# A change to a kernel

A Trainium2 kernel in raw Bass. Each change is traced through the code before it is run; then its result is given, and at the end why.

## The inputs

From the reference program:

~~~python
D_MODEL = 1024
BATCH = 1
SEQ = 1024
DEPTH = 2
D_MIX = D_MODEL
A_WIDTH = D_MIX // 2
A_GROUPS = 8
A_GDIM = A_WIDTH // A_GROUPS
CHUNK = 128
B_HEADS = 8
HEAD_DIM = (D_MIX - A_WIDTH) // B_HEADS
B_WIDTH = B_HEADS * HEAD_DIM
IDX_HEADS = 8
IDX_DIM = HEAD_DIM
TOPK_MAX = 256
Q_BLOCK = 128
ROPE_THETA = 10000.0
LN_EPS = 1e-5
ALPHA = (2.0 * DEPTH) ** 0.25
BETA = (8.0 * DEPTH) ** -0.25
SPLITS = (A_WIDTH, A_WIDTH, A_WIDTH, B_WIDTH, HEAD_DIM, HEAD_DIM, B_WIDTH,
          IDX_HEADS * IDX_DIM, IDX_DIM, IDX_HEADS)
D_IN = sum(SPLITS)
SPLIT_POINTS = tuple(int(p) for p in np.cumsum(SPLITS)[:-1])
DEPTH_2 = 1
GRID_W = 64
PLE_DIM = 256
ATT_HEADS = 8
ATT_KV_HEADS = 2
HEAD_DIM_2 = 128
DN_HEADS = 8
DN_DK = 128
DN_DV = 128
CONV_K = 5
CHUNK_2 = 64
EPS = 1e-6
ATT_W = ATT_HEADS * HEAD_DIM_2
KV_W = ATT_KV_HEADS * HEAD_DIM_2
DN_KW = DN_HEADS * DN_DK
DN_VW = DN_HEADS * DN_DV
_drawn_inputs = setup_inputs
def setup_inputs(seed=0):
    out = dict(first_inputs(seed))
    for name, value in second_inputs(seed + 1).items():
        if name != "x":
            out[name + "_2"] = value
    return out
def setup_inputs(seed=0):
    import zlib
    import numpy as np
    out = dict(_drawn_inputs(seed))
    spreads = {}
    factors = {'v_norm_g': 8.0,
     'v_norm_b': 8.0,
     'b_spatial': 8.0,
     'norm_pre_2': 2.885,
     'q_norm_2': 8.0,
     'k_norm_2': 8.0,
     'dn_norm_2': 21.26,
     'norm_post_2': 13.985,
     'ple_norm_2': 18.176}
    for name, (base, spread) in spreads.items():
        noise = np.random.default_rng([zlib.crc32(name.encode()), seed]).standard_normal(out[name].shape)
        drawn = base * np.exp(spread * noise) if base else spread * noise
        out[name] = __import__('jax').numpy.asarray(drawn.astype(out[name].dtype))
    for name, factor in factors.items():
        out[name] = (out[name] * factor).astype(out[name].dtype)
    return out
~~~

## The kernel

This version passes the check below. Parts that the changes do not touch are left out, as marked.

~~~python
from contextlib import ExitStack
import numpy as np
import concourse.bass as bass
from concourse import mybir
F32 = mybir.dt.float32
F32R = mybir.dt.float32r
I32 = mybir.dt.int32
U32 = mybir.dt.uint32
ALU = mybir.AluOpType
ACT = mybir.ActivationFunctionType
AX = mybir.AxisListType.X
P = 128
SEQ = 1024
D = 1024
NT = SEQ // P
KC = D // P
HALF = 512
# ... lines 18 to 21 left out
HEADS = 8
HD = 64
# ... lines 24 to 32 left out
SC_OFF = [0]
# ... lines 34 to 37 left out
QH, KVH = 8, 2
# ... lines 39 to 76 left out
class Core:
    def __init__(self, nc, t, keep):
        self.nc, self.t, self.keep, self.n = nc, t, keep, 0
        self.sems = []
        self.out_stored = [nc.alloc_semaphore(f"out_stored{i}") for i in range(3)]
        self.ps = keep.enter_context(nc.psum_tensor("psum", [P, 8, HALF], F32))
    def sem(self, name):
        self.n += 1
        self.sems.append(self.nc.alloc_semaphore(f"{name}_{self.n}"))
        return self.sems[-1]
    def recycle_semaphores(self):
        self.nc.all_engine_barrier()
        self.nc.clear_and_free_semaphores(self.sems)
        self.nc.all_engine_barrier()
        self.sems = []
    def sb(self, ctx, name, shape, dt=F32, side="left"):
        self.n += 1
        return ctx.enter_context(self.nc.sbuf_tensor(name, shape, dt, side=side))
class Layer:
    def __init__(self, k, ctx):
        l = k.layer
        self.qs = k.sb(ctx, f"qs_{l}", [P, HEADS, SEQ], F32R)
        self.ks = k.sb(ctx, f"ks_{l}", [P, 2, SEQ], F32R)
        self.val = k.sb(ctx, f"val_{l}", [P, NT, 2, HD])
        self.widx = k.sb(ctx, f"widx_{l}", [P, NT, HEADS])
        self.score = k.sb(ctx, f"score_{l}", [P, SC_OFF[-1]])
# ... lines 103 to 119 left out
class Conditioning:
    def __init__(self, k, jobs, wa, homes):
        self.k, self.jobs, self.bufs, self.acc, self.wa = k, jobs, len(wa), homes, wa
        self.pieces = KC * len(jobs)
        self.s_w = [k.sem(f"w_ada{i}") for i in range(len(wa))]
        self.s_zero, self.s_bias, self.s_acc, self.s_col, self.s_kept = (k.sem(n) for n in (
            "acc_zero", "bias_loaded", "accumulated", "mod_columns", "mod_kept"))
# ... lines 127 to 136 left out
        j, kc = divmod(r, KC)
# ... lines 138 to 144 left out
        j, kc = divmod(r, KC)
# ... lines 146 to 163 left out
class FirstTile:
    def __init__(self, k, ctx, l):
        self.k, self.l = k, l
        self.w_qi = k.sb(ctx, f"w_qi_{l}", [P, KC, HALF], side="right")
        self.w_sm = k.sb(ctx, f"w_sm_{l}", [P, KC, SMALL], side="right")
        self.x = k.sb(ctx, f"x_first_{l}", [P, D], side="right")
        self.hf = k.sb(ctx, f"hf_first_{l}", [P, KC, P], side="right")
        self.st = k.sb(ctx, f"st_first_{l}", [P, 2, 6], side="right")
        self.mv = k.sb(ctx, f"mv_first_{l}", [P, 2], side="right")
        self.rs = k.sb(ctx, f"rstd_first_{l}", [P, 1], side="right")
        self.power = k.sb(ctx, f"power_first_{l}", [P, 1], side="right")
        (self.s_x, self.s_w, self.s_st, self.s_mv, self.s_pow, self.s_rstd, self.s_xn, self.s_xT, self.s_hf) = (
            k.sem(n) for n in ("first_loaded", "first_w_loaded", "first_stats", "first_mean_var", "first_pow", "first_rstd",
                               "first_xn", "first_xT", "first_hT"))
    def load_x(self, sp, x_in):
        sp.dma_start(self.x[:, :], x_in[0:P, :]).then_inc(self.s_x, 16)
    def load_w(self, sp):
        w = self.k.t["w_in"][self.l].rearrange("(k p) n -> p k n", p=P)
        sp.dma_start(self.w_qi[:, :, :], w[:, :, QI0:KI0]).then_inc(self.s_w, 16)
        sp.dma_start(self.w_sm[:, :, 0:2 * HD], w[:, :, K0:ZB0]).then_inc(self.s_w, 16)
        sp.dma_start(self.w_sm[:, :, 2 * HD:], w[:, :, KI0:D_IN]).then_inc(self.s_w, 16)
# ... lines 185 to 190 left out
    def rstd(self, pool):
        pool.memset(self.power[:, :], -0.5).then_inc(self.s_pow, 1)
        pool.wait_ge(self.s_mv, 1)
        pool.tensor_scalar(self.rs[:, :], self.mv[:, 1:2], LN_EPS, None, ALU.add).then_inc(self.s_pow, 1)
        pool.wait_ge(self.s_pow, 2)
        pool.tensor_tensor(self.rs[:, :], self.rs[:, :], self.power[:, :], ALU.pow).then_inc(self.s_rstd, 1)
# ... lines 197 to 207 left out
        for kc in range(KC):
# ... lines 209 to 211 left out
class InputsAhead:
    def __init__(self, k, ctx):
        self.k = k
        self.w0 = k.sb(ctx, "fw0", [P, 2, KC, HALF], F32R, side="right")
        self.hs0 = k.sb(ctx, "fhs0", [P, 2, KC, P], F32R, side="right")
        self.x1 = k.sb(ctx, "fx1", [P, D], side="right")
        self.npre = k.sb(ctx, "npre", [P, KC], side="right")
        self.ss = k.sb(ctx, "fss_ahead", [P, 2], side="right")
        self.rs = k.sb(ctx, "frs_ahead", [P, 2], side="right")
        self.power = k.sb(ctx, "fpow_ahead", [P, 1], side="right")
        (self.s_np, self.s_sx, self.s_pow, self.s_rx, self.s_xn, self.s_xT, self.s_hf, self.s_hi, self.s_lo, self.s_st,
         self.s_whi, self.s_wlo) = (k.sem(n) for n in (
             "pre_norm_loaded", "ahead_squares", "ahead_pow", "ahead_rstd", "ahead_xn", "ahead_xT", "ahead_h_float",
             "ahead_h_hi", "ahead_h_lo", "ahead_h_stored", "ahead_w_hi", "ahead_w_lo"))
        self.s_x = [k.sem(f"ahead_x_loaded{i}") for i in range(2)]
        self.s_w = [k.sem(f"ahead_w_loaded{i}") for i in range(4)]
# ... lines 228 to 234 left out
    def load_x(self, sp, n):
        sp.dma_start(self.x[n][:, :], self.k.t["x2"][n * P:(n + 1) * P, :]).then_inc(self.s_x[n], 16)
    def load_w(self, sp, v):
        if v >= 4:
            sp.wait_ge(self.s_wlo, v - 3)
        sp.dma_start(self.raw[v % 4], self.k.t["w_in_2"][0, v * P:(v + 1) * P, AK0:AK0 + HALF]).then_inc(self.s_w[v % 4], 16)
# ... lines 241 to 247 left out
    def square(self, act, n):
        act.wait_ge(self.s_x[n], 16)
        if n:
            act.wait_ge(self.s_sx, n)
        act.activation(self.hf[:, :], self.x[n][:, :], ACT.Square, accum_out=self.ss[:, n:n + 1]).then_inc(self.s_sx, 1)
    def rstd(self, pool, n):
        if n == 0:
            pool.memset(self.power[:, :], -0.5).then_inc(self.s_pow, 1)
        pool.wait_ge(self.s_sx, n + 1)
        pool.tensor_scalar(self.rs[:, n:n + 1], self.ss[:, n:n + 1], 1.0 / D, EPS, ALU.mult, ALU.add).then_inc(self.s_pow, 1)
        pool.wait_ge(self.s_pow, n + 2)
        pool.tensor_tensor(self.rs[:, n:n + 1], self.rs[:, n:n + 1], self.power[:, :], ALU.pow).then_inc(self.s_rx, 1)
# ... lines 260 to 269 left out
        for kc in range(KC):
# ... lines 271 to 282 left out
def stage_conditioning(k, first):
    nc, t, ps = k.nc, k.t, k.ps
    with ExitStack() as ctx:
# ... lines 286 to 292 left out
        turns = k.sb(ctx, "turns", [P, 2, NT, HD // 2])
# ... lines 294 to 298 left out
        block = ctx.enter_context(nc.Block())
# ... lines 300 to 365 left out
def stage_index_inputs(k, l, x_in, h, first):
    nc, t, ps = k.nc, k.t, k.ps
    XB = 2
    with ExitStack() as ctx:
        xb = [first.x[:, :], h.score[:, 0:D]]
# ... lines 371 to 376 left out
        rstd = k.sb(ctx, f"rstd_{l}", [P, NT])
# ... lines 378 to 386 left out
        s_x = [k.sem(f"x_loaded{i}") for i in range(XB)]
# ... lines 388 to 390 left out
        s_hf, s_hi, s_lo = k.sem("hT_float"), k.sem("hT_hi"), k.sem("hT_lo")
# ... lines 392 to 398 left out
        block = ctx.enter_context(nc.Block())
# ... lines 400 to 571 left out
def stage_select(k, l, h, block):
# ... lines 573 to 584 left out
    with ExitStack() as ctx:
        ring = h.qs[:, :, :].rearrange("p r (x n) -> p r x n", x=2)
        RING, STAGING, LEAD, TMP = HEADS, 3, 2, 4
        PRE_RING, PRE, PRE_TILES, LAG = 4, KC, NT // 2, 5
        SLICES = len(CHUNKS) * KC
        pre = k.sb(ctx, f"prering_{l}", [P, PRE_RING, 2, HALF], F32R)
        stg = [k.sb(ctx, f"stg{i}_{l}", [P, HALF]) for i in range(STAGING)]
# ... lines 592 to 609 left out
        s_st = [k.sem(f"stored{i}") for i in range(TMP)]
        s_hi, s_lo, s_used, s_mm, s_ev, s_pre = (k.sem(n) for n in (
# ... lines 612 to 754 left out
        def _(pool):
# ... lines 756 to 770 left out
            def step(bits, i, found):
                r = i if bits is HI_BITS else len(HI_BITS) + i
                last = i == len(bits) - 1
                following = bits[i + 1:i + 3] + [0.0, 0.0]
# ... lines 775 to 883 left out
            dve.wait_ge(s_found, 1)
            dve.tensor_scalar(cand[:, OWN:NB].bitcast(I32), whigh[:, :], -1.0, 32768.0, ALU.mult, ALU.add)
            link(dve.tensor_scalar(kept[:, OWN:NB].bitcast(I32), wlow[:, :], -1.0, 0.5, ALU.mult, ALU.add))
            link(dve.tensor_tensor(cur[:, OWN:NB], cand[:, OWN:NB], kept[:, OWN:NB], ALU.bitwise_or))
            finish(range(OWN, NB))
        done = Store()
        done.s_mm, done.early, done.all = s_mm, PRE_TILES, NT * len(CHUNKS)
# ... lines 891 to 897 stand in the diff
    TILE = (1, 2, 3, 4, 5, 6, 7, 0)
    VT = NT // 2
    scale = float(HD ** -0.5)
    VALUE_SLOTS = 3
    ROWS = GH // 2 * P
    with ExitStack() as ctx:
        zb = [k.sb(ctx, f"zb{i}_{l}", [P, 4, P]) for i in range(2)]
        yb = [k.sb(ctx, f"yb{i}_{l}", [P, 4, P]) for i in range(2)]
        ya = [k.sb(ctx, f"ya{i}_{l}", [P, 4, P]) for i in range(VT)]
        free_bias = k.sb(ctx, f"free_bias_{l}", [P, FREE_BLOCKS * P])
        pm = [k.sb(ctx, f"pm{i}_{l}", [P, SEQ]) for i in range(PM)]
        pT = [k.sb(ctx, f"pT{i}_{l}", [P, NT, 2, GH // 2, P]) for i in range(2)]
        mx = k.sb(ctx, f"mx_{l}", [P, N])
        nm = k.sb(ctx, f"nm_{l}", [P, N])
        rs = k.sb(ctx, f"rs_{l}", [P, N])
        ri = k.sb(ctx, f"ri_{l}", [P, N])
        gq = [k.sb(ctx, f"gq{i}_{l}", [P, HALF]) for i in range(2)]
        sq = [k.sb(ctx, f"gsq{i}_{l}", [P, HEADS, 2, HD]) for i in range(2)]
        cosq = k.sb(ctx, f"gcos_{l}", [P, HEADS, 2, HD // 2])
        sinq = k.sb(ctx, f"gsin_{l}", [P, HEADS, 2, HD // 2])
# ... lines 918 to 927 stand in the diff
        power = k.sb(ctx, f"gpow_{l}", [P, VT])
        s_qk, s_msk, s_nm, s_exp, s_ri, s_T, s_pT, s_pv, s_km, s_zs, s_y, s_ch = (k.sem(n) for n in (
            "scores", "masked", "neg_max", "exps", "inverse_sums", "turned", "turned_kept", "values", "mix_kept",
            "z_times_values", "y_b", "dve_chain"))
        s_in, s_hi, s_lo, s_mv, s_rstd, s_vc, s_vg, s_vn, s_uz, s_wm, s_mix, s_pow = (k.sem(n) for n in (
            "inputs", "q_hi", "q_lo", "mean_var", "rstd", "v_centred", "v_scaled", "v_normed", "u_times_z", "w_masked",
            "mixed", "power"))
# ... lines 935 to 938 left out
        s_bst = [k.sem(f"y_b_stored{i}") for i in range(2)]
        s_ast = [k.sem(f"y_a_stored{i}") for i in range(2)]
# ... lines 941 to 952 left out
        turn_at, extra_at = [6], []
# ... lines 954 to 956 left out
        def q_turn(m):
            return 4 * m if m < 2 else extra_at[HEADS * (m - 2) + 6]
# ... lines 959 to 962 left out
        def _(sp):
            def load_q(m):
                if m >= 2:
                    sp.wait_ge(s_lo, m - 1)
                sp.dma_start(gq[m % 2][:, :], t["pj"][0, :, TILE[m], :]).then_inc(s_q[m % 2], 16)
            def load_zb(i):
                if i >= 2:
                    sp.wait_ge(s_y, 2 * (i - 1))
                cols = slice(TILE[i] * P, (TILE[i] + 1) * P)
                sp.dma_start(zb[i % 2][:, :, :], t["pj_zbT"][:, :, cols]).then_inc(s_zb[i % 2], 16)
# ... lines 973 to 984 left out
            def store_b(i):
                sp.wait_ge(s_y, 2 * (i + 1))
                cols = slice(TILE[i] * P, (TILE[i] + 1) * P)
                sp.dma_start(t["yTd"][:, 4:8, cols], yb[i % 2][:, :, :]).then_inc(s_bst[i % 2], 16)
            def store_a(m):
                sp.wait_ge(s_pT, y_turn(m) + 1)
                sp.dma_start(t["yTd"][:, 0:4, m * P:(m + 1) * P], ya[m % VT][:, :, :]).then_inc(s_ast[m % 2], 16)
            sp.wait_ge(done.s_mm, done.early)
            for i in range(done.TMP):
                sp.wait_ge(done.s_st[i], 16 * (NT // done.TMP))
            load_q(0)
            load_q(1)
            sp.wait_ge(done.s_lo, done.slices)
            sp.dma_start(ws[:, :, :], t["w_spatial"][l].rearrange("g t s -> t g s")).then_inc(s_ws, 16)
            load_q(2)
            sp.wait_ge(done.s_mm, done.all)
            for i in range(done.TMP):
                sp.wait_ge(done.s_st[i], 16 * (done.all // done.TMP))
# ... lines 1003 to 1012 left out
            for i in range(NT):
# ... lines 1014 to 1021 left out
                if i in (2, 5):
                    b = i // 3
                    load_za(VT * b + 2)
                    load_za(VT * b + 3)
                if i in (4, 7):
                    b = i // 3 - 1
                    for j in range(VT):
                        store_a(VT * b + j)
                if i == 4:
# ... lines 1031 to 1040 stand in the diff
            def scores(n):
                p, hd = divmod(n, HEADS)
                i = TILE[p]
                if hd == 0:
                    pe.wait_ge(s_pT, q_turn(p) + 2)
                if n >= 2:
                    pe.wait_ge(s_msk, n - 1)
# ... lines 1048 to 1052 left out
                mm.then_inc(s_qk, 1)
            def turn(u, tiles):
                if u >= 2:
                    pe.wait_ge(s_pT, u - 1)
                for j in range(len(tiles)):
                    mm = pe.transpose(ps[:, 4 + u % 2, j * P:(j + 1) * P], tiles[j], ident)
                mm.then_inc(s_T, 1)
            def turn_probs(n):
                pe.wait_ge(s_exp, n + 1)
                for q, part in enumerate(parts(n // HEADS)):
                    turn(turn_at[n] + q, [pm[n % PM][:, kb * P:(kb + 1) * P] for kb in part])
            def turn_q(m):
                pe.wait_ge(s_lo, m + 1)
# ... lines 1066 to 1072 left out
            def mix(b, j):
                if j == 0:
                    pe.wait_ge(s_wm, 1)
                    pe.wait_ge(s_vn, VT * (b + 1))
# ... lines 1077 to 1083 left out
            def inverse_rows(v):
                pe.wait_ge(s_ri, v + 1)
                if v:
                    pe.wait_ge(s_y, v)
# ... lines 1088 to 1092 left out
            def values(v, slot):
                i = TILE[v // 2]
                if slot == 0:
                    inverse_rows(v)
                    pe.wait_ge(s_pT, turn_at[GH * v + 3] + len(parts(v // 2)))
                for kb in range(slot * (i + 1) // VALUE_SLOTS, (slot + 1) * (i + 1) // VALUE_SLOTS):
                    for b in range(2):
                        mm = pe.matmul(ps[HD * b:HD * (b + 1), 6, 0:ROWS], h.val[:, kb, b, :], pT[v % 2][:, kb, b, :, :],
                                       start=(kb == 0), stop=(kb == i))
                    if kb == i:
                        mm.then_inc(s_pv, 1)
            pe.wait_ge(done.s_ev, done.all - NT + 2)
            turn_q(0)
            pe.wait_ge(s_ws, 16)
            for q in range(2):
                turn(2 + q, [ws[:, g, :] for g in range(4 * q, 4 * q + 4)])
            turn_q(1)
            pe.wait_ge(done.s_ev, done.all)
            for n in range(AHEAD):
                scores(n)
# ... lines 1113 to 1121 stand in the diff
                    turn_y(y_after(n))
                if mix_after(n) is not None:
                    mix(*mix_after(n))
            for slot in range(VALUE_SLOTS):
                values(N // GH - 1, slot)
        @block.scalar
        def _(act):
            def exps(n):
                keys = (TILE[n // HEADS] + 1) * P
# ... lines 1131 to 1133 left out
            def turned(u):
                act.wait_ge(s_T, u + 1)
                return ps[:, 4 + u % 2, :].rearrange("p (b q) -> p b q", b=4)
            def keep_probs(n):
                i, hd = divmod(n, HEADS)
                v = n // GH
                if n % GH == 0 and v >= 2:
                    act.wait_ge(s_pv, v - 1)
                for q, part in enumerate(parts(i)):
                    m = len(part)
                    src = turned(turn_at[n] + q)
                    act.activation(pT[v % 2][:, part[0]:part[0] + m, n % 2, n % GH // 2, :], src[:, 0:m],
                                   ACT.Copy).then_inc(s_pT, 1)
            def keep_q(m):
                for q in range(2):
                    src = turned(q_turn(m) + q)
                    act.activation(h.qs[:, 4 * q:4 * q + 4, TILE[m] * P:(TILE[m] + 1) * P], src, ACT.Copy).then_inc(s_pT, 1)
            def keep_y(m):
                src = turned(y_turn(m))
                if m >= VT:
                    act.wait_ge(s_ast[m % 2], 16 * ((m - VT) // 2 + 1))
                act.activation(ya[m % VT][:, :, :], src, ACT.Copy).then_inc(s_pT, 1)
            keep_q(0)
            for q in range(2):
                src = turned(2 + q)
                act.activation(wmT[:, 4 * q:4 * q + 4, :], src, ACT.Copy).then_inc(s_pT, 1)
# ... lines 1160 to 1201 left out
        def _(dve):
# ... lines 1203 to 1263 left out
            def centre(b, j):
                dve.wait_ge(s_rstd, b + 1)
                dve.tensor_scalar(gv[:, j, :], gv[:, j, :], mv[:, b, j, 0:1], rstd[:, b, j:j + 1],
                                  ALU.subtract, ALU.mult).then_inc(s_vc, 1)
            def times_z(b, j):
# ... lines 1269 to 1271 left out
                dve.tensor_tensor(uz[:, j, :], uz[:, j, :], za[m % 2][:, :], ALU.mult).then_inc(s_uz, 1)
# ... lines 1273 to 1276 left out
            dve.wait_ge(done.s_mm, done.all)
# ... lines 1278 to 1283 left out
            for n in range(N):
# ... lines 1285 to 1287 left out
                if n % GH == GH - 1:
                    invert(n // GH)
                if n >= 2 * GH and n % GH == 0:
                    gate(n // GH - 2)
# ... lines 1292 to 1295 left out
                if i + 2 < NT and hd == 1:
                    rope_sum(i + 2)
                if i in (1, 4) and hd >= 4:
                    v_stats(i // 3, hd - 4)
                if i in (2, 5) and hd < 4:
                    centre(i // 3, hd)
                if i in (2, 5) and hd >= 4:
# ... lines 1303 to 1360 stand in the diff
                if ahead and n == NT:
# ... lines 1362 to 1382 stand in the diff
            for i in range(3):
                sp.wait_ge(s_st[i], 16 * len(range(i, NT, 3)))
            if ahead:
                sp.wait_ge(ahead.s_st, 16)
        @block.tensor
        def _(pe):
            def part(n, kc):
                for x, (a, b) in enumerate(((0, 0), (0, 1), (1, 0))):
                    for half in range(2):
                        mm = pe.matmul(ps[:, 2 * (n % SLOTS) + half, :], ys[n % YS][:, a, kc, :],
                                       w[:, b, kc, half * HALF:(half + 1) * HALF],
# ... lines 1394 to 1399 stand in the diff
                    if kc == 0:
                        pe.wait_ge(s_ylo, n + 1)
                    part(n, kc)
            for n in range(LEAD, NT):
                pe.wait_ge(s_ylo, n + 1)
                if n >= SLOTS:
                    pe.wait_ge(s_g, n - SLOTS + 1)
                for kc in range(KC):
                    part(n, kc)
            if first:
                pe.wait_ge(s_g, NT - SLOTS + 1)
                first.turn(pe)
            if ahead:
                pe.wait_ge(s_g, NT - SLOTS + 1)
                ahead.turn(pe)
# ... lines 1415 to 1424 stand in the diff
                act.wait_ge(s_wl[kc % STAGING], 16 * (kc // STAGING + 1))
                act.activation(w[:, 0, kc, :], stg[kc % STAGING][:, :], ACT.Copy).then_inc(s_whi, 1)
# ... lines 1427 to 1435 stand in the diff
                ahead.square(act, 1)
                for v in range(4, KC):
                    ahead.w_hi(act, v)
                ahead.scale(act)
        @block.gpsimd
        def _(pool):
# ... lines 1442 to 1449 stand in the diff
                if n + LEAD < NT:
                    y_lo(n + LEAD)
                pool.wait_ge(s_mv, n + 1)
# ... lines 1453 to 1465 stand in the diff
            for kc in range(KC):
                dve.wait_ge(s_whi, kc + 1)
# ... lines 1468 to 1476 stand in the diff
                if n < NT:
                    z = zb[n % 3]
                    if n >= 3:
                        dve.wait_ge(s_st[n % 3], 16 * (n // 3))
                    dve.wait_ge(s_mm, n + 1)
                    dve.tensor_tensor(z[:, :], ps[:, 2 * (n % 4):2 * (n % 4) + 2, :].rearrange("p a b -> p (a b)"),
                                      k.gate[:, l, :], ALU.mult).then_inc(s_g, 1)
                    dve.wait_ge(s_g, n + 1)
                    dve.wait_ge(s_x[n % 2], 16 * (n // 2 + 1))
                    link(dve.scalar_tensor_tensor(z[:, :], xb[n % 2][:, :], float(ALPHA), z[:, :], ALU.mult, ALU.add))
# ... lines 1487 to 1500 left out
def stage_attention_inputs(k, a, ahead):
# ... lines 1502 to 1508 left out
    SLICES, STAGING = CH * KC, 4
    with ExitStack() as ctx:
# ... lines 1511 to 1515 left out
        xb = [k.sb(ctx, "fx0", [P, D]), ahead.x1]
# ... lines 1517 to 1534 left out
        s_x = [k.sem(f"x_loaded{i}") for i in range(2)]
        s_w = [k.sem(f"w_loaded{i}") for i in range(STAGING)]
        s_st = [k.sem(f"h_stored{i}") for i in range(2)]
        block = ctx.enter_context(nc.Block())
# ... lines 1539 to 1545 left out
        def _(sp):
            win = t["w_in_2"][0].rearrange("(k p) n -> p k n", p=P)
            def load_x(n):
                if n >= 3:
                    sp.wait_ge(s_xT, n - 2)
                sp.dma_start(xb[n % 2][:, :], t["x2"][n * P:(n + 1) * P, :]).then_inc(s_x[n % 2], 16)
            def load_w(v):
                c, kc = divmod(v, KC)
                i = v - KC
                if i >= STAGING:
                    sp.wait_ge(s_wlo, i - STAGING + 1)
                sp.dma_start(late[i % STAGING], win[:, kc, COLS[c]:COLS[c] + HALF].rearrange("p (h q) -> p h q", q=P)
                             ).then_inc(s_w[i % STAGING], 16)
# ... lines 1559 to 1581 left out
        def _(pool):
            pool.memset(power[:, :], -0.5).then_inc(s_pow, 1)
            pool.wait_ge(s_pow, 1)
            done = [1]
# ... lines 1586 to 1776 left out
def stage_dense_attention(k, a, branch):
    nc, t, ps = k.nc, k.t, k.ps
    N = NT * QH
# ... lines 1780 to 1782 left out
    with ExitStack() as ctx:
# ... lines 1784 to 1793 left out
        s_qk, s_nm, s_exp, s_ri, s_row, s_rk, s_T, s_pT, s_lo, s_pv, s_o, s_ch = (k.sem(n) for n in (
# ... lines 1795 to 1800 left out
        block = ctx.enter_context(nc.Block())
# ... lines 1802 to 1810 left out
        def _(pe):
            def scores(n):
# ... lines 1813 to 1844 left out
            def values(m, piece):
# ... lines 1846 to 1975 left out
class BranchAhead:
    def __init__(self, k, mem_at):
        row = 4 * SEQ
        at = k.nc.alloc_sbuf_tensor_at
        self.h = [at("ahead_bh_hi", [P, SEQ], F32R, offset=mem_at), at("ahead_bh_lo", [P, SEQ], F32R, offset=mem_at + KC * row)]
        self.h_in = at("ahead_bh_in", [P, SEQ], F32, offset=mem_at + 4 * row)
        self.w_in = at("ahead_bw_in", [P, HALF], F32, offset=mem_at + 5 * row)
        self.w = at("ahead_bw", [P, 2, HALF], F32R, offset=mem_at + (KC - 1) * row)
class MixAhead:
    TILES = 3
    def __init__(self, k, ctx):
        self.ms = [k.sb(ctx, f"mms{i}", [P, 2, KC, P], F32R, side="right") for i in range(self.TILES)]
        self.w0 = k.sb(ctx, "mw0", [P, 2, D], F32R, side="right")
        self.s_mhi, self.s_mlo = k.sem("mix_hi_ahead"), k.sem("mix_lo_ahead")
def stage_branch(k, yT, w_branch, gate_off, silu_off, mix_out, y_in=None, mix_in=None, ahead=None, conv=None, first=None):
# ... lines 1991 to 1994 left out
    RING, STAGING, LEAD, TMP, U = 4, 3, 2, 3, 8
    SLICES = len(kinds) * KC
    DONE = 1 if first else 0
    with ExitStack() as ctx:
# ... lines 1999 to 2001 left out
        stg = [k.sb(ctx, f"bstg{tag}{i}", [P, HALF]) for i in range(STAGING)]
# ... lines 2003 to 2006 left out
        s_y = [k.sem(f"y_loaded{i}") for i in range(2)]
        s_hi, s_lo, s_hhi, s_hlo, s_yhi, s_ylo = (k.sem(n) for n in ("w_hi", "w_lo", "hT_hi", "hT_lo", "y_hi", "y_lo"))
        s_used, s_mm, s_act, s_sm, s_in, s_mul, s_add, s_st = (k.sem(n) for n in (
            "slice_used", "projected", "activated", "silu_used", "mix_loaded", "multiplied", "mixed", "stored"))
        s_chi, s_clo = k.sem("conv_hi_ahead"), k.sem("conv_lo_ahead")
        block = ctx.enter_context(nc.Block())
# ... lines 2013 to 2193 left out
class ConvAhead:
    ROWS, LB = 4 * 3 * HG * D2, 4 * 2 * 16 * HG * 16
    def __init__(self, k, mem_at):
        self.h = k.nc.alloc_sbuf_tensor_at("ahead_h", [P, 2, SEQ], F32R, offset=mem_at + self.ROWS)
        self.w = k.nc.alloc_sbuf_tensor_at("ahead_w", [P, 2, 2, KC * D2], F32R, offset=mem_at + self.ROWS + self.LB)
class Scan:
    def __init__(self, k, ctx, hg):
        def pair(name, *shape):
            return [k.sb(ctx, f"{name}{r}_{hg}", [P, *shape], side="right") for r in range(2)]
        if hg == 0:
            self.jws = k.nc.alloc_sbuf_tensor_at("jws", [P, 2, KC, HG * P // (2 * KC)], F32R,
                                                 offset=k.nc.sbuf_top - 4 * HG * P)
# ... lines 2206 to 2268 left out
def stage_conv(k, hg, hs, d, sc, ahead, block):
# ... lines 2270 to 2277 left out
    with ExitStack() as ctx:
# ... lines 2279 to 2287 left out
        STAGING = 3
# ... lines 2289 to 2329 left out
        def _(sp):
            win = t["w_in_2"][0].rearrange("(k p) n -> p k n", p=P)
            def load_w(c):
                x, h = column(c)
                off = (DQ0, DK0, DV0)[x] + (hg * HG + h) * D2
                if c - BASE >= 2:
                    sp.wait_ge(s_wlo, c - BASE - 1)
                sp.dma_start(wst[c % 2][:, :, :], win[:, :, off:off + D2]).then_inc(s_w[c % 2], 16)
# ... lines 2338 to 2796 left out
        last.column, last.s_mm, last.s_raw, last.s_cv, last.s_T, last.s_vk = C - 1, s_mm, s_raw, s_cv, s_T, s_vk
    return last
def stage_delta(k, hg, d, sc, block, last):
# ... lines 2800 to 2802 left out
    with ExitStack() as ctx:
# ... lines 2804 to 3067 left out
        def _(act):
# ... lines 3069 to 3108 left out
            def square(st):
                i = st - NORMED[0]
                for r in range(2):
                    act.wait_ge(s_o, 2 * st + r + 1)
                    if i:
                        act.wait_ge(s_sum, 2 * (i - 1) + r + 1)
                    act.activation(sq[r][:, :], d.o[:, tile_of(st, r), :, :].rearrange("p h d -> p (h d)"),
                                   ACT.Square).then_inc(s_sq, 1)
# ... lines 3117 to 3274 left out
        def _(dve):
# ... lines 3276 to 3326 left out
            def values(st, r):
# ... lines 3328 to 3433 left out
def stage_mix_out(k, x3, wg, kept):
    nc, t, ps = k.nc, k.t, k.ps
    THREE = ((0, 0), (0, 1), (1, 0))
    LEAD, SLOTS, STAGING, SLICES = kept.TILES, 4, 3, 2 * KC
    FIRST = 2
    with ExitStack() as ctx:
# ... lines 3440 to 3442 left out
        stg = [k.sb(ctx, f"mstg{i}", [P, HALF]) for i in range(STAGING)]
# ... lines 3444 to 3448 left out
        s_np, s_mhi, s_mlo, s_whi, s_wlo, s_mm, s_ss, s_rs, s_y, s_x3, s_pc = (k.sem(n) for n in (
# ... lines 3450 to 3452 left out
        s_x = [k.sem(f"x_loaded{n}") for n in range(NT)]
        s_w = [k.sem(f"w_loaded{i}") for i in range(STAGING)]
        block = ctx.enter_context(nc.Block())
# ... lines 3456 to 3460 left out
        def _(sp):
# ... lines 3462 to 3465 left out
            def load_w(v):
                name = "w_out_2" if v < SLICES else "w_ple_gate_2"
                kc, half = divmod(v % SLICES, 2)
                i = v - FIRST
                if i >= STAGING:
                    sp.wait_ge(s_wlo, i - STAGING + 1)
                sp.dma_start(stg[i % STAGING][:, :], t[name][0].rearrange("(k p) n -> p k n", p=P)
                             [:, kc, half * HALF:(half + 1) * HALF]).then_inc(s_w[i % STAGING], 16)
            def load_x(n):
                sp.dma_start(x3[:, n, :], t["x2"][n * P:(n + 1) * P, :]).then_inc(s_x[n], 16)
# ... lines 3476 to 3519 left out
        def _(act):
# ... lines 3521 to 3528 left out
            def square(n):
                act.wait_ge(s_mm, n + 1)
                if n:
                    act.wait_ge(s_x3, n)
                act.activation(tmp[:, :], ps[:, 2 * (n % SLOTS):2 * (n % SLOTS) + 2, :].rearrange("p a b -> p (a b)"),
                               ACT.Square, accum_out=ss[:, n:n + 1]).then_inc(s_ss, 1)
# ... lines 3535 to 3577 left out
def stage_ple(k, x3, wg):
# ... lines 3579 to 3581 left out
    with ExitStack() as ctx:
# ... lines 3583 to 3593 left out
        s_w, s_pn, s_p, s_whi, s_wlo, s_pT, s_phi, s_plo, s_xT, s_xhi, s_xlo = (k.sem(n) for n in (
# ... lines 3595 to 3597 left out
        s_st = k.out_stored
        block = ctx.enter_context(nc.Block())
# ... lines 3600 to 3692 left out
        def _(dve):
            link = chainer(dve, s_ch)
            def x_lo(n):
                dve.wait_ge(s_xhi, n + 1)
                dve.tensor_tensor(xs[n % 2][:, 1], ps[:, 6:8, :].rearrange("p a (j q) -> p (a j) q", j=4),
                                  xs[n % 2][:, 0].bitcast(F32), ALU.subtract).then_inc(s_xlo, 1)
            x_lo(0)
            for g in range(NT // 2):
                dve.wait_ge(s_phi, g + 1)
                cols = slice(2 * g * P, 2 * (g + 1) * P)
                dve.tensor_tensor(pT[:, 1, :, cols].rearrange("p c (n q) -> p n c q", n=2),
                                  ps[:, g % 2, :].rearrange("p (n c q) -> p n c q", n=2, c=PC),
                                  pT[:, 0, :, cols].bitcast(F32).rearrange("p c (n q) -> p n c q", n=2),
                                  ALU.subtract).then_inc(s_plo, 1)
            x_lo(1)
            dve.wait_ge(s_pn, 16)
            for n in range(NT + 1):
                if n < NT:
                    dve.wait_ge(s_sg, n + 1)
                    dve.wait_ge(s_e, n + 1)
                    if n >= 3:
                        dve.wait_ge(s_st[n % 3], 16 * (n // 3))
# ... lines 3715 to 3726 left out
def build(nc, t):
    keep = ExitStack()
    with keep:
# ... lines 3730 to 3733 left out
        with ExitStack() as first:
            k.modcol = k.sb(first, "modcol", [P, DEPTH, 2 * KC])
            k.gate = k.sb(first, "gate", [P, DEPTH, D])
            k.cond = k.sb(first, "cond", [P, KC])
            k.ropecs = k.sb(first, "ropecs", [P, 2, NT, HD // 2])
            k.rope = k.sb(first, "rope", [P, 2, NT, 2, HD // 2])
            early = ExitStack()
            tile0 = FirstTile(k, early, 0)
            stage_conditioning(k, tile0)
# ... lines 3743 to 3766 stand in the diff
    t = k.t
    with ExitStack() as att:
        a = Store()
        with ExitStack() as qkv:
            branch_ahead = BranchAhead(k, k.nc.sbuf_base)
            a.qT = k.sb(qkv, "q2T", [P, QH, SEQ])
            a.kT = k.sb(qkv, "k2T", [P, KVH, SEQ])
            a.v = k.sb(qkv, "v2", [P, NT, KVH * D2])
            stage_attention_inputs(k, a, inputs)
            early.close()
# ... lines 3777 to 3781 left out
    k.recycle_semaphores()
    mixing = ExitStack()
    with ExitStack() as delta:
# ... lines 3785 to 3791 left out
        with ExitStack() as heads:
# ... lines 3793 to 3797 left out
            for hg in range(DH // HG):
# ... lines 3799 to 3807 left out
                k.recycle_semaphores()
# ... lines 3809 to 3841 left out
~~~

## The check

Each version is built for the chip and then run in the instruction-level simulator with its race detector on. The run must end, and the outputs must be finite and agree with the reference within bounds. A version can fail by a data race, a semaphore race, a deadlock, NaN or inf, wrong values, a read of memory that it has not written, or a refusal by the build. The simulator fills memory that was never written with NaN and refuses most reads of bytes that still belong to an earlier tile.

## Change 1, to the kernel above

~~~diff
--- before.py
+++ after.py
@@ -891,7 +891,7 @@
         done.s_lo, done.slices = s_lo, PRE + SLICES
         done.s_ev, done.s_st, done.TMP = s_ev, s_st, TMP
     return done
-def stage_attend(k, l, h, block, done):
+def stage_attend(k, l, h, block, done, following):
     nc, t, ps = k.nc, k.t, k.ps
     N = NT * HEADS
     PM, AHEAD, GH = 5, 4, 4
@@ -918,10 +918,10 @@
         za = [k.sb(ctx, f"gza{i}_{l}", [P, HALF]) for i in range(2)]
         ws = k.sb(ctx, f"ws_{l}", [P, GROUPS, P])
         gv = k.sb(ctx, f"gv_{l}", [P, VT, HALF])
-        uz = k.sb(ctx, f"guz_{l}", [P, VT, HALF])
         wmT = k.sb(ctx, f"wmT_{l}", [P, GROUPS, P])
         bs = k.sb(ctx, f"bs_{l}", [P, GROUPS])
         vg = k.sb(ctx, f"vg_{l}", [P, 2, A_W])
+        uz = k.sb(ctx, f"guz_{l}", [P, VT, HALF])
         st = k.sb(ctx, f"gst_{l}", [P, VT, 6])
         mv = k.sb(ctx, f"gmv_{l}", [P, 2, VT, 2])
         rstd = k.sb(ctx, f"grstd_{l}", [P, 2, VT])
@@ -1031,10 +1031,17 @@
                     load_u(1)
                     load_za(VT)
                     load_za(VT + 1)
+                if i == 6:
+                    sp.wait_ge(s_lo, NT)
+                    sp.wait_ge(s_T, q_turn(NT - 1) + 2)
+                    following.load_w(sp, range(following.EARLY_W))
+                    sp.wait_ge(s_uz, NT)
+                    for p in range(following.LEAD):
+                        m = following.ORDER[p]
+                        sp.wait_ge(s_ast[m % 2], 16 * (m // 2 + 1))
+                        sp.wait_ge(s_bst[TILE.index(m) % 2], 16 * (TILE.index(m) // 2 + 1))
+                        following.load_y(sp, p)
             store_b(NT - 1)
-            for i in range(2):
-                sp.wait_ge(s_bst[i], 16 * (NT // 2))
-                sp.wait_ge(s_ast[i], 16 * (NT // 2))
         @block.tensor
         def _(pe):
             ident = k.cst[:, C_ID:C_ID + P]
@@ -1113,9 +1120,9 @@
             for n in range(N):
                 if n + AHEAD < N:
                     scores(n + AHEAD)
+                turn_probs(n)
                 if values_after(n) is not None:
                     values(*values_after(n))
-                turn_probs(n)
                 if q_after(n) is not None:
                     turn_q(q_after(n))
                 if y_after(n) is not None:
@@ -1303,58 +1310,92 @@
                     times_z(i // 3, hd - 4)
             for v in range(N // GH - 2, N // GH):
                 gate(v)
-def stage_first_output(k, l, x_in, x_out, first, ahead):
+        following.s_bst, following.s_ast, following.stores = s_bst, s_ast, NT // 2
+        following.s_qk, following.scores, following.s_msk = s_qk, N, s_msk
+        following.s_pv, following.values = s_pv, N // GH
+        following.s_y, following.s_pT, following.turns = s_y, s_pT, turn_at[N]
+class OutputAhead:
+    LEAD, EARLY_W, STAGING = 3, 3, 4
+    ORDER = (1, 2, 3, 0, 4, 5, 6, 7)
+    STG_AT = 4 * (HEADS * SEQ + 2 * SEQ + NT * 2 * HD + NT * HEADS + SC_OFF[-1]) + 4 * (17408 + 512)
+    def __init__(self, k, l, base):
+        self.k, self.l, self.base = k, l, base
+        self.stg = [k.nc.alloc_sbuf_tensor_at(f"ostg{i}_{l}", [P, D], F32, offset=base + self.STG_AT + 4 * D * i)
+                    for i in range(self.EARLY_W)]
+        self.SMALL_AT = self.STG_AT + 4 * D * self.EARLY_W
+        self.yf = [k.nc.alloc_sbuf_tensor_at(f"oyf_early{i}_{l}", [P, KC, P], F32,
+                                             offset=base + self.SMALL_AT + 256 + 4 * D * i) for i in range(self.LEAD)]
+        self.s_wl = [k.sem(f"w_loaded{i}") for i in range(self.STAGING)]
+        self.s_yl = [k.sem(f"early_y_loaded{i}") for i in range(self.LEAD)]
+    def load_w(self, sp, slices):
+        for kc in slices:
+            sp.dma_start(self.stg[kc % self.STAGING][:, :], self.k.t["w_out"][self.l, kc * P:(kc + 1) * P, :]).then_inc(
+                self.s_wl[kc % self.STAGING], 16)
+    def load_y(self, sp, p):
+        m = self.ORDER[p]
+        sp.dma_start(self.yf[p][:, :, :], self.k.t["yTd"][:, :, m * P:(m + 1) * P]).then_inc(self.s_yl[p], 16)
+def stage_first_output(k, l, x_in, x_out, first, ahead, block, begun):
     nc, t, ps = k.nc, k.t, k.ps
     with ExitStack() as ctx:
         w = k.sb(ctx, f"w_out_{l}", [P, 2, KC, D], F32R)
-        STAGING = 4
-        stg = [k.sb(ctx, f"ostg{i}_{l}", [P, D]) for i in range(STAGING)]
-        LEAD, SLOTS = 3, 4
-        YF = YS = 3 if ahead else 4
+        STAGING, LEAD, SLOTS, ORDER = begun.STAGING, begun.LEAD, 4, begun.ORDER
+        YF, YS = 2, 3 if ahead else 4
+        gb = k.sb(ctx, f"ogb_{l}", [P, 2, D])
+        xb = [k.sb(ctx, f"oxb0_{l}", [P, D])]
         yf = [k.sb(ctx, f"oyf{i}_{l}", [P, KC, P]) for i in range(YF)]
-        ys = [k.sb(ctx, f"oys{i}_{l}", [P, 2, KC, P], F32R) for i in range(YS)]
+        ys = [k.sb(ctx, f"oys{i}_{l}", [P, 2, KC, P], F32R) for i in range(3)]
+        zb = [k.sb(ctx, f"ozb{i}_{l}", [P, D]) for i in range(3)]
+        xb.append(k.sb(ctx, f"oxb1_{l}", [P, D]))
+        begun.stg.append(k.sb(ctx, f"ostg3_{l}", [P, D]))
+        stg = begun.stg
+        k.sb(ctx, f"opad_{l}", [P, (begun.base + begun.STG_AT - nc.sbuf_base) // 4])
+        k.sb(ctx, f"oheld_{l}", [P, begun.EARLY_W * D])
+        s_wl = begun.s_wl
         if ahead:
             ahead.lend(stg)
-        s_wl = [k.sem(f"w_loaded{i}") for i in range(STAGING)]
         s_yl = [k.sem(f"y_loaded{i}") for i in range(YF)]
         s_whi, s_wlo, s_yhi, s_ylo = (k.sem(n) for n in ("w_hi", "w_lo", "y_hi", "y_lo"))
-        xb = [k.sb(ctx, f"oxb{i}_{l}", [P, D]) for i in range(2)]
-        zb = [k.sb(ctx, f"ozb{i}_{l}", [P, D]) for i in range(3)]
-        gb = k.sb(ctx, f"ogb_{l}", [P, 2, D])
         st = k.sb(ctx, f"ost_{l}", [P, 2, 6])
         mv = k.sb(ctx, f"omv_{l}", [P, NT, 2])
         rstd = k.sb(ctx, f"orstd_{l}", [P, NT])
         power = k.sb(ctx, f"opow_{l}", [P, 1])
+        assert nc.sbuf_base <= begun.base + begun.SMALL_AT + 256
+        if YS > 3:
+            k.sb(ctx, f"oheld_small_{l}", [P, (begun.base + begun.SMALL_AT + 256 - nc.sbuf_base) // 4])
+            ys.append(k.sb(ctx, f"oys3_{l}", [P, 2, KC, P], F32R))
         s_gb, s_mm, s_g, s_mv, s_rstd, s_pow, s_o, s_ch = (k.sem(n) for n in (
             "gb_loaded", "projected", "gated", "mean_var", "rstd", "pool_chain", "done",
             "dve_chain"))
         s_x = [k.sem(f"x_loaded{i}") for i in range(2)]
         s_st = [k.sem(f"x_stored{i}") for i in range(3)]
-        block = ctx.enter_context(nc.Block())
         @block.sync
         def _(sp):
             def load_y(n):
-                if n >= YF:
+                if n >= LEAD + YF:
                     sp.wait_ge(s_ylo, n - YF + 1)
-                sp.dma_start(yf[n % YF][:, :, :], t["yTd"][:, :, n * P:(n + 1) * P]).then_inc(s_yl[n % YF], 16)
-            for kc in range(KC):
-                if kc < LEAD:
-                    load_y(kc)
+                m = ORDER[n]
+                sp.dma_start(yf[n % YF][:, :, :], t["yTd"][:, :, m * P:(m + 1) * P]).then_inc(s_yl[n % YF], 16)
+            sp.wait_ge(begun.s_pv, begun.values)
+            for kc in range(begun.EARLY_W, KC):
                 if kc >= STAGING:
                     sp.wait_ge(s_wlo, kc - STAGING + 1)
-                sp.dma_start(stg[kc % STAGING][:, :], t["w_out"][l, kc * P:(kc + 1) * P, :]).then_inc(
-                    s_wl[kc % STAGING], 16)
-            for n in range(LEAD, LEAD + 1):
-                load_y(n)
+                begun.load_w(sp, (kc,))
+                if kc == STAGING:
+                    for i in range(2):
+                        sp.wait_ge(begun.s_bst[i], 16 * begun.stores)
+                        sp.wait_ge(begun.s_ast[i], 16 * begun.stores)
+                    load_y(LEAD)
+                    load_y(LEAD + 1)
             sp.dma_start(gb[:, 0, :], t["ln_g"][l:l + 1, :].to_broadcast([P, D])).then_inc(s_gb, 16)
             sp.dma_start(gb[:, 1, :], t["ln_b"][l:l + 1, :].to_broadcast([P, D])).then_inc(s_gb, 16)
             def load_x(n):
-                sp.dma_start(xb[n % 2][:, :], x_in[n * P:(n + 1) * P, :]).then_inc(s_x[n % 2], 16)
+                m = ORDER[n]
+                sp.dma_start(xb[n % 2][:, :], x_in[m * P:(m + 1) * P, :]).then_inc(s_x[n % 2], 16)
             load_x(0)
             for n in range(NT + 1):
                 if n:
                     sp.wait_ge(s_mv, n)
-                if 0 < n < NT - LEAD:
+                if 1 < n < NT - LEAD:
                     load_y(n + LEAD)
                 if n + 1 < NT:
                     load_x(n + 1)
@@ -1362,21 +1403,23 @@
                     ahead.store_h(sp)
                 if n:
                     sp.wait_ge(s_o, n)
-                    sp.dma_start(x_out[(n - 1) * P:n * P, :], zb[(n - 1) % 3][:, :]).then_inc(s_st[(n - 1) % 3], 16)
+                    m = ORDER[n - 1]
+                    sp.dma_start(x_out[m * P:(m + 1) * P, :], zb[(n - 1) % 3][:, :]).then_inc(s_st[(n - 1) % 3], 16)
                 if first and n == 3:
-                    sp.wait_ge(s_st[0], 16)
+                    first.load_w(sp)
+                if first and n == 5:
+                    sp.wait_ge(s_st[0], 32)
                     first.load_x(sp, x_out)
-                    first.load_w(sp)
                 if ahead and n == 3:
                     sp.wait_ge(s_st[0], 16)
                     sp.wait_ge(s_wlo, KC)
-                    ahead.load_x(sp, 0)
+                    ahead.load_x(sp, 1)
                     ahead.load_npre(sp)
                     for v in range(4):
                         ahead.load_w(sp, v)
-                if ahead and n == 4:
-                    sp.wait_ge(s_st[1], 16)
-                    ahead.load_x(sp, 1)
+                if ahead and n == 5:
+                    sp.wait_ge(s_st[0], 32)
+                    ahead.load_x(sp, 0)
                 if ahead and n in (5, 6):
                     ahead.load_w(sp, 2 * n - 6)
                     ahead.load_w(sp, 2 * n - 5)
@@ -1394,6 +1437,9 @@
                                        start=(kc == 0 and x == 0), stop=(kc == KC - 1 and x == 2))
                 if kc == KC - 1:
                     mm.then_inc(s_mm, 1)
+            pe.wait_ge(begun.s_msk, begun.scores)
+            pe.wait_ge(begun.s_pT, begun.turns)
+            pe.wait_ge(begun.s_y, begun.values)
             for kc in range(KC):
                 pe.wait_ge(s_wlo, kc + 1)
                 for n in range(LEAD):
@@ -1415,10 +1461,18 @@
         @block.scalar
         def _(act):
             def y_hi(n):
-                act.wait_ge(s_yl[n % YF], 16 * (n // YF + 1))
+                if n < LEAD:
+                    act.wait_ge(begun.s_yl[n], 16)
+                else:
+                    act.wait_ge(s_yl[n % YF], 16 * (len(range(LEAD + (n - LEAD) % YF, n + 1, YF))))
+                if n == 1:
+                    act.wait_ge(begun.s_pv, begun.values)
+                if n == LEAD:
+                    act.wait_ge(s_ylo, LEAD)
                 if n >= YS:
                     act.wait_ge(s_mm, n - YS + 1)
-                act.activation(ys[n % YS][:, 0], yf[n % YF][:, :, :], ACT.Copy).then_inc(s_yhi, 1)
+                act.activation(ys[n % YS][:, 0], (begun.yf[n] if n < LEAD else yf[n % YF])[:, :, :], ACT.Copy).then_inc(s_yhi, 1)
+            act.wait_ge(begun.s_qk, begun.scores)
             for kc in range(KC):
                 if kc < LEAD:
                     y_hi(kc)
@@ -1427,9 +1481,9 @@
             for n in range(LEAD, NT):
                 y_hi(n)
                 if ahead and n == NT - 2:
-                    ahead.square(act, 0)
                     for v in range(4):
                         ahead.w_hi(act, v)
+                    ahead.square(act, 0)
             if first:
                 first.modulate(act)
             if ahead:
@@ -1442,8 +1496,8 @@
             pool.memset(power[:, :], -0.5).then_inc(s_pow, 1)
             def y_lo(n):
                 pool.wait_ge(s_yhi, n + 1)
-                pool.tensor_tensor(ys[n % YS][:, 1], yf[n % YF][:, :, :], ys[n % YS][:, 0].bitcast(F32),
-                                   ALU.subtract).then_inc(s_ylo, 1)
+                pool.tensor_tensor(ys[n % YS][:, 1], (begun.yf[n] if n < LEAD else yf[n % YF])[:, :, :],
+                                   ys[n % YS][:, 0].bitcast(F32), ALU.subtract).then_inc(s_ylo, 1)
             for n in range(LEAD):
                 y_lo(n)
             for n in range(NT):
@@ -1453,13 +1507,13 @@
                 pool.tensor_scalar(rstd[:, n:n + 1], mv[:, n, 1:2], LN_EPS, None, ALU.add).then_inc(s_pow, 1)
                 pool.wait_ge(s_pow, n + 2)
                 pool.tensor_tensor(rstd[:, n:n + 1], rstd[:, n:n + 1], power[:, :], ALU.pow).then_inc(s_rstd, 1)
-                if first and n == 5:
+                if first and n == 6:
                     first.rstd(pool)
                 if ahead and 3 <= n < 7:
                     ahead.w_lo(pool, 2 * n - 6)
                     ahead.w_lo(pool, 2 * n - 5)
-                if ahead and 4 <= n < 6:
-                    ahead.rstd(pool, n - 4)
+                if ahead and 5 <= n < 7:
+                    ahead.rstd(pool, n - 5)
         @block.vector
         def _(dve):
             link = chainer(dve, s_ch)
@@ -1468,9 +1522,9 @@
                 dve.tensor_tensor(w[:, 1, kc, :], stg[kc % STAGING][:, :], w[:, 0, kc, :].bitcast(F32),
                                   ALU.subtract).then_inc(s_wlo, 1)
             for n in range(NT + 1):
-                if first and n == 6:
+                if first and n == 7:
                     first.stats(dve)
-                if first and n == 7:
+                if first and n == 8:
                     first.normalise(dve)
                 if ahead and 6 <= n < NT:
                     ahead.normalise(dve, n - 6)
@@ -3743,24 +3797,27 @@
             for l in range(DEPTH):
                 x_in = t["x"][0] if l == 0 else t["x1"]
                 k.layer = l
+                joined = ExitStack()
+                begun = None
                 with ExitStack() as layer:
+                    base = k.nc.sbuf_base
                     h = Layer(k, layer)
-                    joined = ExitStack()
                     with ExitStack() as projecting:
                         h.hT = k.sb(projecting, f"hT_{l}", [P, 2, KC, SEQ], F32R)
                         h.kis = k.sb(projecting, f"kis_{l}", [P, 2, SEQ], F32R)
                         stage_index_inputs(k, l, x_in, h, tile0)
                         early.close()
+                        k.recycle_semaphores()
+                        begun = OutputAhead(k, l, base)
                         block = joined.enter_context(k.nc.Block())
                         done = stage_select(k, l, h, block)
-                    stage_attend(k, l, h, block, done)
-                    joined.close()
-                k.recycle_semaphores()
+                    stage_attend(k, l, h, block, done, begun)
                 if l + 1 < DEPTH:
                     tile0, inputs = FirstTile(k, early, l + 1), None
                 else:
                     tile0, inputs = None, InputsAhead(k, early)
-                stage_first_output(k, l, x_in, t["x1"] if l == 0 else t["x2"], tile0, inputs)
+                stage_first_output(k, l, x_in, t["x1"] if l == 0 else t["x2"], tile0, inputs, block, begun)
+                joined.close()
             k.recycle_semaphores()
         second_block(k, inputs, early)
 def second_block(k, inputs, early):
~~~

### Trace

1. The diff in order.
 - `stage_attend` takes `following`. `uz` moves behind `vg`.
 - SP at `i == 6` loads three `w_out` slices and three early y tiles. The closing `s_bst`/`s_ast` waits go.
 - PE runs `turn_probs(n)` before `values`.
 - Attend exports semaphores and counts to `following`.
 - New `OutputAhead` holds `stg` and `yf` at fixed SBUF offsets, with `s_wl` and `s_yl`.
 - `stage_first_output` joins the open block, lays its buffers out again, sets `YF = 2`, `YS` 3 or 4, and follows `ORDER = (1, 2, 3, 0, 4, 5, 6, 7)`.
 - SP: `load_x` and stores follow `ORDER`, and `first.load_x` and `ahead.load_x` are retimed; `ahead.load_x(sp, 0)` moves to n = 5.
 - PE gets three opening waits; ACT gets waits in `y_hi`, and `ahead.square(act, 0)` goes after four `w_hi`.
 - Pool: `ahead.rstd` is retimed to n = 5, 6 and `first.rstd` to 6. DVE: the `first` calls move to 7, 8.
 - `build`: the recycle moves to after `stage_index_inputs`; the block closes after the output stage.

2. PE reorder: can `turn_probs(n)` ahead of `values` block? `keep_probs(4v)` waits `s_pv >= v - 1`, so `values(v-2)` must be finished. Only `values(15)` runs after the loop, so `values(v-2)` has to be issued earlier; `values_after` is left out, so its exact n is unseen. If the three slots follow their group directly, the last of `values(v-2)` falls at n = 4v-1 or earlier, ahead of `turn_probs(4v)`. Transposes use banks 4 and 5, values use bank 6, so the banks stay apart.

3. Where do the early buffers lie? In attend words: zb 1024, yb 1024, ya 2048, pm 5120 and pT 8192 make 17408. The four N-wide tensors add 256, and the constant 512 leaves 256 for `free_bias`, i.e. `FREE_BLOCKS` = 2 (its line is left out). The three `stg` tiles (3072 words) then cover gq (1024) and sq (2048). SP waits `s_lo >= 8` and the last q turn in `s_T` first, which retires both.

4. `begun.yf` starts 64 words into cosq and spans 3072 words: cosq, sinq, za, ws and the first 64 words of gv. `s_uz >= NT` retires za. Could the last `mix(1, 0)` still read gv? The mix body, `mix_after`, and SP lines 1014 to 1021 are left out, so this remains open. The Pool memset of `power`, which lands in old cosq bytes, likewise depends on unseen attend code.

5. The output layout over live attend data. `w` hi covers qs; ACT waits `begun.s_qk >= 64` before it. `w[:, 1, 2]` covers val; DVE waits `s_whi >= 3`, and ACT reaches that only after `y_hi(1)`, which waits `s_pv >= 16`. `gb` covers yb and parts of zb and ya; SP waits all `s_bst` and `s_ast` at `kc == STAGING` before that. `ostg3` lies in pT, behind SP's `sp.wait_ge(begun.s_pv, begun.values)`. These overlays are ordered by the quoted waits.

6. The y ring. Tiles 3 and 4 are loaded at `kc == 4`; `1 < n < 5` gives `load_y(5)`, `(6)`, `(7)` at n = 2, 3, 4. ACT's count for n = 5 is `len(range(3, 6, 2))` = 2, so 32, which matches loads 3 and 5 on `s_yl[1]`. With `YS` = 4, `ys[3]` covers early yf; `act.wait_ge(s_ylo, LEAD)` precedes that write.

7. The tile order. Tile 0 of x2 is position 3, stored at SP n = 4 into `s_st[0]`, whose count becomes 32. Tile 1 is position 0, count 16. The new waits of 32 and 16 pick the right rows, which explains why `ahead.load_x(sp, 0)` had to go from n = 3 to n = 5.

8. Does anything need x tile 0 before SP can get to n = 5? This is layer 1, where `ahead` is set. At n = 5 SP passes, in order, `sp.wait_ge(s_mv, 5)`, `sp.wait_ge(s_o, 5)`, the store of position 4, `sp.wait_ge(s_st[0], 32)`, then `ahead.load_x(sp, 0)`. So the load needs `s_o` at 5: position 4 finished.

9. What does position 4 need? Its normalisation uses `rstd[:, 4]`, which Pool writes in iteration n = 4, incrementing `s_rstd` to 5. The finishing DVE lines are left out, but the store sends a tile that cannot be final without that value. Pool's iteration 4 opens with `if n + LEAD < NT: y_lo(n + LEAD)`: 4 + 3 = 7 < 8, so `y_lo(7)` runs first. It waits `s_yhi >= 8`, supplied by ACT's `y_hi(7)`.

10. ACT's order in `for n in range(LEAD, NT)`: `y_hi(6)`, then since n = NT - 2 = 6, `ahead.w_hi` for v = 0..3, then `ahead.square(act, 0)`, and only then `y_hi(7)`. `square` begins with `act.wait_ge(self.s_x[0], 16)`. The only increment is `load_x(sp, 0)`. The Trainium skill's PSUM page gives ScalarE a strict FIFO queue, so `y_hi(7)` cannot pass the blocked square.

11. The cycle: ACT square(0) waits on SP n = 5; SP waits `s_o` 5; DVE needs `s_rstd` 5; Pool is held in `y_lo(7)`; that waits for ACT's `y_hi(7)`, behind square(0). Could an earlier release exist? Before the change the load was at SP n = 3, needing `s_o` 3 and hence Pool iteration 2, with `y_lo(5)` only; no cycle then. Moving `w_hi` ahead of the square does not help, since `y_hi(7)` still follows it.

12. Other retimed items. `ahead.load_w(4)` at n = 5 stands behind the blocked load, so it cannot break the cycle. For layer 0, `first.load_x` is awaited by `first` code after the main y work, with `first.stats` at DVE n = 7; the ACT call `first.modulate` follows the whole `y_hi` loop, so layer 0 has no such ring.

13. Weighing: the gv overlap and the `power` memset are only possible races on unseen lines. The ring of step 11 holds on every schedule once layer 1's output stage runs, and no printed line opens it. The forecast is that the run stops with ACT, SP, Pool and DVE waiting on each other.

Verdict before the run: it deadlocks (chance of passing: 4 in 100).

### Result

The version deadlocked.

~~~text
DeadlockException: Deadlock detected!
simulate(): machine quiescent with 21 timeline(s) still parked — deadlock:
  core 0 I-13658: parked on SemWait { wait: SyncWait { sync_type: semaphore, id: 202, ant_name: Some("done_520"), wait_mode: sem_ge_imm, wait_value: Some(5), wait_reg: None }, receive_overhead_ns: 0 }
  core 0 I-14045: parked on SemWait { wait: SyncWait { sync_type: semaphore, id: 195, ant_name: Some("y_lo_509"), wait_mode: sem_ge_imm, wait_value: Some(8), wait_reg: None }, receive_overhead_ns: 12 }
  core 0 I-14152: parked on SemWait { wait: SyncWait { sync_type: semaphore, id: 184, ant_name: Some("ahead_x_loaded0_483"), wait_mode: sem_ge_imm, wait_value: Some(16), wait_reg: None }, receive_overhead_ns: 8 }
  core 0 I-14218: parked on SemWait { wait: SyncWait { sync_type: semaphore, id: 194, ant_name: Some("y_hi_508"), wait_mode: sem_ge_imm, wait_value: Some(8), wait_reg: None }, receive_overhead_ns: 35 }
[cut]
~~~

## Trying a fix

Step 11 found it: `done_520` at 5 is SP, `y_hi_508` at 8 Pool, `ahead_x_loaded0_483` at 16 ACT, and `y_lo_509` at 8 PE; DVE is not in the cut list. The repair must issue `y_hi(7)` before `square(act, 0)`; the late load stays, since tile 0 needs it.

~~~diff
--- before.py
+++ after.py
@@ -1484,8 +1484,8 @@
                     for v in range(4):
                         ahead.w_hi(act, v)
-                    ahead.square(act, 0)
             if first:
                 first.modulate(act)
             if ahead:
+                ahead.square(act, 0)
                 ahead.square(act, 1)
                 for v in range(4, KC):
~~~

`y_hi(7)` now frees Pool's `y_lo(7)` and `rstd[:, 4]`, so `s_o` can reach 5 and SP can load tile 0. The squares keep their order, so the `s_sx` counts hold. Pool's `w_lo(4)` then waits for ACT's `w_hi(4)`, whose load follows at SP n = 5, so no new ring shows. The open overlaps of steps 3 and 4, and the left-out bodies of the `ahead` calls, remain the risk. Chance of passing: 77 in 100.

The patched version passed the check.

The run confirms that the ring is gone and that no other fault stops the patched version; it was not run on a chip. The patch cures the fault, giving up only the square's place ahead of `y_hi(7)`.

The try's "must issue `y_hi(7)` before `square(act, 0)`" is too strong, and tile 0 does not need its load as late as n = 5. Tile 0 is stored at SP n = 4, so loading it there, after `s_st[0]` reaches 32, should also break the ring (not run).

## Why change 1 failed

The rule that decides the case is the Trainium skill's PSUM page: ScalarE and GpSimdE queues are strict FIFO, so nothing issued behind a blocked wait on the same queue can satisfy that wait, directly or through other engines.

Before the change, the load at SP n = 3 needed no `y_lo` later than `y_lo(5)`, whose `y_hi(5)` ACT issues ahead of the square. The DVE lines that consume `rstd` are left out, so that link is inferred from the data dependence.

A chip would therefore hang too (not run).

The trace in hindsight. The verdict was right, and steps 9 to 11 decided it.

Step 7 is false in "had to go from n = 3 to n = 5": tile 0 is position 3, stored by SP at n = 4, so the load could follow that store at n = 4, where `s_o` need only be 4 (not run).

Step 6's "Tiles 3 and 4 are loaded at `kc == 4`" is false as worded: these are positions 3 and 4, that is tiles 0 and 4 by `ORDER`; its counts hold.

Step 3's `FREE_BLOCKS` = 2 is inferred from the constant 512 in `STG_AT`, and step 5's placing of `gb` and `ostg3` rests on `SC_OFF[-1]`, whose line is left out. Step 2 leans on the unseen `values_after`.

The doubts of step 4, `gv` and `power`, stand unchanged in the patched version; its pass answers them for the simulator only.

To carry over. When a load, or any other instruction that another engine waits for, is moved later on its queue, find the engine that waits for it and check what that engine still owes behind the wait; here ACT owed `y_hi(7)`, which Pool needed before SP could reach the load.
